# A change to a kernel

A Trainium2 kernel in Tile. Each change is traced through the code before it is run; then its result is given, and at the end why.

## The inputs

From the reference program:

~~~python
D_MODEL = 2048
BATCH = 1
SEQ = 256
DEPTH = 1
CHUNK = 64
MIX_W = D_MODEL // 2
N_BRANCH = 3
LRU_W = MIX_W
LRU_BLOCKS = 16
LRU_BW = LRU_W // LRU_BLOCKS
CONV_W = 4
LRU_C = 8.0
ATT_HEADS = 8
ATT_HD = MIX_W // ATT_HEADS
ATT_LEFT_CHUNKS = 8
ATT_BAND = (ATT_LEFT_CHUNKS + 1) * CHUNK
MAX_REL = 128
N_REL = 2 * MAX_REL + 1
SSM_W = MIX_W
SSM_GROUP = 16
SSM_G = SSM_W // SSM_GROUP
SSM_P = 64
FFN_HIDDEN = -(-8 * D_MODEL // (3 * 256)) * 256
IN_SPLITS = [LRU_W, LRU_W, MIX_W, MIX_W, MIX_W, SSM_W]
IN_W = sum(IN_SPLITS) + N_BRANCH * D_MODEL
NORM_EPS = 1e-6
MASK_VALUE = -1e30
kernel_name = "hybrid_gated_lru_chunkattn_s5_encoder"
~~~

The reference program's inputs, by name, type and shape:

~~~text
x: float32 [1, 256, 2048]
norm_mix_g: float32 [1, 2048]
w_in: float32 [1, 2048, 12288]
gate_bias: float32 [1, 3, 2048]
lru_conv_w: float32 [1, 4, 1024]
lru_conv_b: float32 [1, 1024]
lru_wa: float32 [1, 16, 64, 64]
lru_ba: float32 [1, 1024]
lru_wx: float32 [1, 16, 64, 64]
lru_bx: float32 [1, 1024]
lru_lambda: float32 [1, 1024]
attn_rel_bias: float32 [1, 8, 257]
ssm_a_re: float32 [1, 64, 64]
ssm_a_im: float32 [1, 64, 64]
ssm_b_re: float32 [1, 64, 64, 16]
ssm_b_im: float32 [1, 64, 64, 16]
ssm_c_re: float32 [1, 64, 16, 64]
ssm_c_im: float32 [1, 64, 16, 64]
ssm_d: float32 [1, 1024]
ssm_log_step: float32 [1, 64]
ssm_w_glu: float32 [1, 1024, 2048]
w_branch: float32 [1, 3, 1024, 2048]
w_out: float32 [1, 2048, 2048]
norm_ffn_g: float32 [1, 2048]
w_ffn_gate: float32 [1, 2048, 5632]
w_ffn_up: float32 [1, 2048, 5632]
w_ffn_down: float32 [1, 5632, 2048]
norm_final_g: float32 [2048]
~~~

## The kernel

This version passes the check below. Parts that the changes do not touch are left out, as marked.

~~~python
import math
from contextlib import ExitStack
import numpy as np
import concourse.bass as bass
import concourse.tile as tile
from concourse import mybir
from concourse._compat import with_exitstack
F32 = mybir.dt.float32
F32R = mybir.dt.float32r
BF16 = mybir.dt.bfloat16
I32 = mybir.dt.int32
AF = mybir.ActivationFunctionType
ALU = mybir.AluOpType
AX = mybir.AxisListType
P = 128
S = 256
D = 2048
KT = D // P
MW = 1024
HID = 5632
NH = 8
EPS = 1e-6
MASK = -1e30
UK = 2
RAWB = 4
LEAD = 5
PARTB = 3
AHEAD = 2
WARM = 9
NORM_STEP = 13
NQ = 3
FFN_ORDER = 'p0 p0 g p1 p1 u p2 p2 u g g g g u u u'
FIRST_ORDER = 'g g g u u u p0 p0 g p1 p1 g g u u u'
DOWN_ORDER = ('g g g g u u u u p0 p0 g p1 p1 u p2 p2 g g g g u u u u',
              'g g g g u u u p0 p0 g p1 p1 u g g g u u u u')
ROOM = 0.4
LO_WEIGHT = 1.22
ROOM_ACT = 1.5
W_AP = 0.2
W_MIN = 0.15
MAGIC = 12582912.0
LOG2E = 1.4426950408889634
LN2_HI = 0.693359375
LN2_LO = -2.12194440e-4
TWO_PI = 2.0 * math.pi
PI_C1 = 6.28125
PI_C2 = float(np.array([np.float32(TWO_PI - PI_C1).view(np.uint32) & np.uint32(0xFFFFF000)], np.uint32).view(np.float32)[0])
PI_C3 = float(TWO_PI - PI_C1 - PI_C2)
SIN_S = 6.283185005187988
RB_EXT = 384
C_ID = 0
C_IOTA = 128
C_BM = 384
C_CM = 386
C_HPI = 390
C_TINY = 391
C_N = 392
R_G1, R_G2, R_CW, R_CB, R_BA, R_BX, R_LAM, R_D, R_S5 = 0, 16, 32, 64, 72, 80, 88, 96, 104
R_N = 200
class Meter:
    def __init__(self, eng, load, key, weigh):
        self._eng, self._load, self._key, self._weigh = eng, load, key, weigh
    def __getattr__(self, name):
        fn = getattr(self._eng, name)
        def call(*args, **kw):
            self._load[self._key] += self._weigh(name, args, kw)
            return fn(*args, **kw)
        return call
def _free(ap):
    n = 1
    for s in ap.shape[1:]:
        n *= s
    return n
def _weigh_vec(name, args, kw):
    n = _free(args[0]) / 960.0
    per = {"tensor_scalar": 0.55, "tensor_copy": 0.8, "memset": 0.55, "tensor_tensor_scan": 2.0}.get(name, 1.0)
    if name in ("tensor_scalar", "scalar_tensor_tensor") and not isinstance(args[2], float):
        return W_AP + n
    return W_MIN + per * n
def _weigh_act():
    tables = {AF.Exp: {0}, AF.Tanh: {0, 11}, AF.Gelu_apprx_tanh: {11}, AF.Sin: {9}, AF.Sqrt: {3}}
    now = [3]
    def weigh(name, args, kw):
        if name == "dma_start":
            return 0.05
        w = 0.2 + _free(args[0]) / 1200.0
        if name == "activation":
            need = tables.get(args[2])
            if need and now[0] not in need:
                now[0] = min(need)
                w += 0.3
            if "accum_out" in kw:
                w += 0.1
        return w
    return weigh
def _weigh_pe(name, args, kw):
    n = _free(args[0])
    return 0.109 if name == "transpose" else (0.2267 if n == 512 else 0.0009 * n + 0.02)
@with_exitstack
def trunk(
    ctx: ExitStack, tc: tile.TileContext,
    x, w_in, gate_bias, attn_rel_bias, ssm_w_glu, w_branch, w_out,
    w_ffn_gate, w_ffn_up, w_ffn_down, norm_final_g, x_fm, params, lru_bd, ssm_b, ssm_c, consts, out,
):
    nc = tc.nc
    ctx.enter_context(tc.manual_schedule())
    state = {"done": 0}
    load = {"vec": 0.0, "act": 0.0, "pe": 0.0}
    vec = Meter(nc.vector, load, "vec", _weigh_vec)
    act = Meter(nc.scalar, load, "act", _weigh_act())
    pe = Meter(nc.tensor, load, "pe", _weigh_pe)
    pool = nc.gpsimd
    x, out, w_in, w_glu, w_out = x[0], out[0], w_in[0], ssm_w_glu[0], w_out[0]
    w_gate, w_up, w_down = w_ffn_gate[0], w_ffn_up[0], w_ffn_down[0]
    const = ctx.enter_context(tc.tile_pool(name="const", bufs=1))
    wp = ctx.enter_context(tc.tile_pool(name="wp", bufs=3))
    big = ctx.enter_context(tc.tile_pool(name="big", bufs=1))
    tp = ctx.enter_context(tc.tile_pool(name="tp", bufs=2))
    pm = ctx.enter_context(tc.tile_pool(name="pm", bufs=4, space=bass.MemoryType.PSUM))
    ps = ctx.enter_context(tc.tile_pool(name="ps", bufs=2, space=bass.MemoryType.PSUM))
    taken = {"sm": -9}
    def sm(name):
        taken["sm"] = state["done"]
        return ps.tile([P, 512], F32, tag="sm", name=name, bufs=2)
    def sm_free():
        while state["done"] < taken["sm"] + 1:
            yield None
    xa = big.tile([P, 2, D], F32, tag="A", name="xa")
    xf = big.tile([P, KT, S], F32, tag="B", name="xf")
    cst = const.tile([P, C_N], F32, name="cst")
    prm = const.tile([P, R_N], F32, name="prm")
    warm = tp.tile([P, 512], BF16, tag="t", name="warm")
    wsc = const.tile([P, 1], F32, name="wsc")
# ... lines 134 to 139 left out
    iota = cst[:, C_IOTA:C_IOTA + S]
    g1 = prm[:, R_G1:R_G1 + KT]
    def split(dst_hi, dst_lo, src, scale=None):
        if scale is None:
            act.copy(dst_hi, src)
            vec.tensor_sub(dst_lo, src, dst_hi.bitcast(F32))
        else:
            act.activation(dst_hi, src, AF.Identity, scale=scale)
            vec.scalar_tensor_tensor(dst_lo, src, scale, dst_hi.bitcast(F32), ALU.mult, ALU.subtract)
    def rstd_of(dst, ss, scr):
        v, t = scr[:, 0:2], scr[:, 2:4]
        vec.tensor_scalar(v, ss, 1.0 / D, EPS, ALU.mult, ALU.add)
        act.activation(t, v, AF.Sqrt)
        vec.reciprocal(dst, t)
        vec.tensor_mul(t, dst, dst)
        vec.tensor_mul(t, t, v)
        vec.tensor_scalar(t, t, -0.5, 1.5, ALU.mult, ALU.add)
        vec.tensor_mul(dst, dst, t)
    def expacc(dst, src, tmp):
# ... lines 159 to 173 left out
        yield 0
    steps = []
    raws, his, los = {}, {}, {}
    on_load, on_step, place = {}, {}, {}
    paired = {}
    late, late_pe = {}, {}
    def later(n, fn):
        late.setdefault(state["done"] + n, []).append(fn)
    def later_pe(n, fn):
        late_pe.setdefault(state["done"] + n, []).append(fn)
    def add_job(src, kt, c0, body, pre=None):
        for k0 in range(0, kt, UK):
            steps.append((src, k0, c0, body, kt, pre if k0 == 0 else None))
    def load_unit(i):
        if i >= len(steps):
            return
        if i in on_load:
            on_load[i]()
        if i in paired:
            return
        src, k0, c0 = steps[i][:3]
        raw = wp.tile([P, UK, 512], F32, tag="raw", name="raw", bufs=RAWB)
        raws[i] = raw
        if i > 1:
            nc.sync.dma_start(
                raw, src[k0 * P:(k0 + UK) * P, c0:c0 + 512].rearrange("(k p) n -> p k n", p=P))
        else:
            for kk in range(UK):
                if i == 0:
                    nc.sync.dma_start(xf[:, kk, :], x_fm[:, kk, :])
                nc.sync.dma_start(raw[:, kk, :], src[(k0 + kk) * P:(k0 + kk + 1) * P, c0:c0 + 512])
    def hi_part(i, kk=slice(None)):
        if i >= len(steps):
            return
        if i not in his:
            if i in place:
                his[i], los[i] = place[i]()
            else:
                his[i] = wp.tile([P, UK, 512], F32R, tag="hi", name="hi", bufs=PARTB)
                los[i] = wp.tile([P, UK, 512], F32R, tag="lo", name="lo", bufs=PARTB)
        if i in paired:
            paired[i].high(i)
        else:
            act.copy(his[i][:, kk, :], raws[i][:, kk, :])
    def lo_part(i, kk=slice(None)):
        if i in paired:
            paired[i].low(i)
        elif i < len(steps):
            vec.tensor_sub(los[i][:, kk, :], raws[i][:, kk, :], his[i][:, kk, :].bitcast(F32))
    def as_body(get_x, evac):
        acc = {}
        def body(i, k0, kt):
            xh, xl = get_x()
            if k0 == 0:
                for h in range(2):
                    acc[h] = pm.tile([P, 512], F32, tag="mm", name="mm")
            hi, lo = his.pop(i), los.pop(i)
            raws.pop(i)
            for kk in range(UK):
                k = k0 + kk
                for h in range(2):
                    hs = slice(h * P, (h + 1) * P)
                    pe.matmul(acc[h], xh[:, k, hs], hi[:, kk, :], start=k == 0, stop=False)
                    pe.matmul(acc[h], xl[:, k, hs], hi[:, kk, :], start=False, stop=False)
                    pe.matmul(acc[h], xh[:, k, hs], lo[:, kk, :], start=False, stop=k == kt - 1)
            if k0 + UK == kt:
                evac(dict(acc))
        return body
    xth = big.tile([P, KT, S], F32R, tag="TH", name="xth")
    xtl = big.tile([P, KT, S], F32R, tag="TL", name="xtl")
    def transpose_tokens(src, kt0, name):
        t = sm(name)
        for i in range(2):
            for h in range(2):
                pe.transpose(t[:, i * S + h * P:i * S + (h + 1) * P], src(h, kt0 + i), ident)
        return t
    def load_x(c):
        if c > 0:
            nc.sync.dma_start(xf[:, 2 * c:2 * c + 2, :], x_fm[:, 2 * c:2 * c + 2, :])
    def load_xa(i):
        h, q = divmod(i, 2)
        nc.sync.dma_start(xa[:, h, q * MW:(q + 1) * MW], x[h * P:(h + 1) * P, q * MW:(q + 1) * MW])
    def prep_x(c):
        for k in (2 * c, 2 * c + 1):
            split(xth[:, k, :], xtl[:, k, :], xf[:, k, :], g1[:, k:k + 1])
    mix = ctx.enter_context(ExitStack())
    mx = mix.enter_context(tc.tile_pool(name="mx", bufs=1))
    ss = const.tile([P, 2], F32, name="ss")
    scr = const.tile([P, 4], F32, name="scr")
    rstd = const.tile([P, 2], F32, name="rstd")
    ssx = const.tile([P, 2, 2], F32, name="ssx")
    def x_square(i):
        h, q = divmod(i, 2)
        junk = mx.tile([P, MW], F32, tag="bd", name="junk")
        act.activation(junk, xa[:, h, q * MW:(q + 1) * MW], AF.Square, accum_out=ssx[:, h, q:q + 1])
        if i == 3:
            vec.tensor_reduce(ss, ssx, AX.X, ALU.add)
            rstd_of(rstd, ss, scr)
    u = mx.tile([P, NH, S], F32, name="u")
    yt = {}
    O_LX, O_LG, O_Q, O_K, O_V, O_U, O_G = 0, 1024, 2048, 3072, 4096, 5120, 6144
    ready = set()
    def proj_job(off, evac, pre=None):
        def when_normed(acc):
            later(max(1, NORM_STEP + 1 - state["done"]), lambda: evac(acc))
        add_job(w_in, KT, off, as_body(lambda: (xth, xtl), when_normed), pre)
    def fm_evac(name, dst):
        def evac(acc):
            t = tp.tile([P, 2, 512], F32, tag="t", name="tm")
            for h in range(2):
                act.activation(t[:, h, :], acc[h], AF.Identity, scale=rstd[:, h:h + 1])
            def turn():
                for m in (0, 2):
                    tt = transpose_tokens(lambda h, k: t[:, h, k * P:(k + 1) * P], m, "fm_ps")
                    later(1, lambda m=m, tt=tt: act.copy(dst(m), tt.rearrange("p (k s) -> p k s", k=2)))
                later(2, lambda: ready.add(name))
            later_pe(1, turn)
        return evac
    for hf in range(2):
        proj_job(O_U + hf * 512, fm_evac(f"u{hf}", lambda m, hf=hf: u[:, 4 * hf + m:4 * hf + m + 2, :]))
    lru = {}
    def lru_dst(hf, i):
        def dst(m):
            if (hf, i) not in lru:
                lru[hf, i] = mx.tile([P, 4, S + 3], F32, tag="m4", name=("xp", "gt")[i], bufs=5)
                if i == 0:
                    pool.memset(lru[hf, i][:, :, 0:3], 0.0)
            t = lru[hf, i]
            return t[:, m:m + 2, 3:] if i == 0 else t[:, m:m + 2, :S]
        return dst
    for hf in range(2):
        proj_job(O_LX + hf * 512, fm_evac(f"lx{hf}", lru_dst(hf, 0)))
        proj_job(O_LG + hf * 512, fm_evac(f"lg{hf}", lru_dst(hf, 1)))
    merged = {}
    gb = {}
    def gate_jobs(br):
        def bias():
            if br == 0:
                merged[0] = big.tile([P, 2, D], F32, tag="B", name="merged")
                gb[br] = merged[0]
            else:
                gb[br] = big.tile([P, 2, D], F32, tag="A", name=f"gb{br}")
            act.dma_start(gb[br][:, 0, :], gate_bias[0, br].partition_broadcast(P))
        def pre():
            later_pe(3, bias)
        for n in range(4):
            cs = slice(n * 512, (n + 1) * 512)
            def evac(acc, cs=cs):
                g = gb[br]
                for h in (1, 0):
                    vec.scalar_tensor_tensor(g[:, h, cs], acc[h], rstd[:, h:h + 1], g[:, 0, cs], ALU.mult, ALU.add)
                def squash():
                    for h in range(2):
                        act.activation(g[:, h, cs], g[:, h, cs], AF.Tanh, scale=0.5)
                later(1, squash)
            proj_job(O_G + br * D + n * 512, evac, pre if n == 0 else None)
    def branch_jobs(br, need):
        for n in range(4):
            cs = slice(n * 512, (n + 1) * 512)
            pre = (lambda: drain(need)) if n == 0 else None
            get = lambda: yt[br]
            tg = {}
            if br == 2:
                def evac_glu(acc, tg=tg):
                    def do():
                        t = tp.tile([P, 2, 512], F32, tag="t", name="tg")
                        for h in range(2):
                            act.activation(t[:, h, :], acc[h], AF.Tanh, scale=0.5)
                        tg[0] = t
                    later(1, do)
                add_job(w_glu, NH, n * 512, as_body(get, evac_glu), pre)
                pre = None
            def evac(acc, n=n, cs=cs, tg=tg):
                def do():
                    g, m = gb[br], merged[0]
                    for h in range(2):
                        if br == 0:
                            vec.scalar_tensor_tensor(m[:, h, cs], m[:, h, cs], 1.0, acc[h], ALU.add, ALU.mult)
                        elif br == 1:
                            vec.scalar_tensor_tensor(g[:, h, cs], g[:, h, cs], 1.0, acc[h], ALU.add, ALU.mult)
                            vec.tensor_add(m[:, h, cs], m[:, h, cs], g[:, h, cs])
                        else:
                            t = tg[0]
                            vec.scalar_tensor_tensor(t[:, h, :], t[:, h, :], 1.0, acc[h], ALU.add, ALU.mult)
                            vec.scalar_tensor_tensor(t[:, h, :], g[:, h, cs], 1.0, t[:, h, :], ALU.add, ALU.mult)
                            vec.scalar_tensor_tensor(m[:, h, cs], t[:, h, :], 0.5, m[:, h, cs], ALU.mult, ALU.add)
                    if br == 1 and n == 3:
                        ready.add("br1")
                    if br == 2:
                        later_pe(1, lambda: merged_transposes(n))
                later(1, do)
            add_job(w_branch[0, br], NH, n * 512, as_body(get, evac), pre)
    mt = {}
    def merged_transposes(n):
        if n == 0:
            mt[0] = (big.tile([P, KT, S], F32R, tag="TH", name="mth"), big.tile([P, KT, S], F32R, tag="TL", name="mtl"))
        mh, ml = mt[0]
        for k0 in (4 * n, 4 * n + 2):
            t = transpose_tokens(lambda h, k: merged[0][:, h, k * P:(k + 1) * P], k0, "mt_ps")
            v = t.rearrange("p (k s) -> p k s", k=2)
            later(1, lambda k0=k0, v=v: split(mh[:, k0:k0 + 2, :], ml[:, k0:k0 + 2, :], v))
    gate_jobs(0)
    branch_jobs(0, "lru")
    qkv = {}
    def qkv_dst(nm, hf):
        def dst(m):
            if (nm, hf) not in qkv:
                qkv[nm, hf] = mx.tile([P, 4, S], F32, tag="m4", name=nm, bufs=5)
            return qkv[nm, hf][:, m:m + 2, :]
        return dst
    for hf in range(2):
        for nm, off in (("q", O_Q), ("k", O_K)):
            proj_job(off + hf * 512, fm_evac(f"{nm}{hf}", qkv_dst(nm, hf)))
        def evac_v(acc, hf=hf):
            qkv["v", hf] = mx.tile([P, 2, 512], F32, tag="m4", name="v", bufs=5)
            for h in range(2):
                act.activation(qkv["v", hf][:, h, :], acc[h], AF.Identity, scale=rstd[:, h:h + 1])
            later(1, lambda: ready.add(f"v{hf}"))
# ... lines 392 to 396 left out
    def gen_lru():
        lam = prm[:, R_LAM:R_LAM + 8]
        lp = const.tile([P, 9, 8], F32, name="lp")
        ab, e, s, s2, pl, sp2, sp4n, hba, hbx = (lp[:, i, :] for i in range(9))
        vec.scalar_tensor_tensor(ab, lam, -1.0, lam, ALU.mult, ALU.min)
        yield from expacc(e, ab, const.tile([P, 4, 8], F32, name="ea"))
# ... lines 403 to 419 left out
        lt = big.tile([P, 4, 4, S], F32, tag="A", name="lt")
        for hf in range(2):
            bd = mx.tile([P, 2, 4, P], F32, tag="bd", name="bd")
            act.dma_start(bd, lru_bd[:, hf])
            while not (f"lx{hf}" in ready and f"lg{hf}" in ready):
                yield None
            xp, gt = lru[hf, 0], lru[hf, 1]
            gt = gt[:, :, :S]
            xc = mx.tile([P, 4, S + 3], F32, tag="m4", name="xc", bufs=5)[:, :, :S]
# ... lines 429 to 436 left out
                def col(r):
                    return prm[:, r + j:r + j + 1]
# ... lines 439 to 488 left out
            if hf == 0:
                while "s5prep" not in ready:
                    yield None
                yt[0] = tuple(mx.tile([P, NH, S], F32R, tag=f"y{i}", name=f"ya{i}") for i in range(2))
# ... lines 493 to 496 left out
    def gen_att():
        while "q0" not in ready:
            yield None
        rbs = mx.tile([NH, RB_EXT], F32, tag="pt", name="rbs", bufs=2)
# ... lines 501 to 508 left out
        for hf in range(2):
            bt = mx.tile([P, 2, 4, P], F32, tag="bd", name="bt")
# ... lines 511 to 517 left out
            if first:
                yt[1] = tuple(mx.tile([P, NH, S], F32R, tag=f"y{i}", name=f"yb{i}") for i in range(2))
                first = False
            q, k, v = (qkv[n, hf] for n in "qkv")
            for pr in range(2):
                s = mx.tile([P, 2, 384], F32, tag="s", name="s")
                st = mx.tile([P, 3, 2, 2], F32, tag="st", name="st", bufs=2)
# ... lines 525 to 566 left out
                for i in range(2):
                    pt = mx.tile([P, 384], F32, tag="pt", name="pt", bufs=2)
# ... lines 569 to 583 left out
                for i in range(2):
                    h = 4 * hf + 2 * pr + i
                    split(yt[1][0][:, h, :], yt[1][1][:, h, :], ops[i][:, :S])
                yield 1
    hpi = cst[:, C_HPI:C_HPI + 1]
    s5 = {"tab": 0, "rot": 0, "bc": -1, "bu": {}, "tabs": {}, "y": 0}
    sbc, sbu = (tc.dram_tile([2, NH, P, S], F32R, name=f"s5_{n}") for n in "bu")
    def to_scratch(dst, b0, src):
        st = mx.tile([P, 2, 2, S], F32R, tag="T2", name="stage")
        act.copy(st[:, 0], src)
        yield 0
        vec.tensor_sub(st[:, 1], src, st[:, 0].bitcast(F32))
        yield 1
        for i in range(2):
            pool.dma_start(dst[i, b0:b0 + 2].rearrange("b p s -> p b s"), st[:, i])
        yield 1
    def load_bc(b):
        bc = mx.tile([P, 2, 4, S], F32R, tag="bc", name="bc")
        for i, src, order in ((0, sbc, (0, 0, 1)), (1, sbu, (0, 1, 0))):
            for k, part in enumerate(order):
                pool.dma_start(bc[32 * k:32 * k + 32, i], src[part, b].rearrange("(j p) s -> p j s", p=32))
        return bc
    def gen_s5():
        ci = mx.tile([P, 2, 32, 16], F32, tag="y0", name="s5ci")
        bt = mx.tile([P, NH, S], F32, tag="y1", name="s5bt")
        act.dma_start(ci, ssm_c)
        act.dma_start(bt, ssm_b)
        sp = mx.tile([P, 11, 32], F32, name="s5par")
# ... lines 612 to 614 left out
        tmp = mx.tile([P, 4, 32], F32, tag="T1", name="eb", bufs=2)
# ... lines 616 to 651 left out
        tmp = mx.tile([P, 2, 32, 16], F32, tag="bc", name="s5ct")
        co = mx.tile([P, 2, 32, 16], F32, name="s5co")
# ... lines 654 to 681 left out
        for b in range(NH):
            ct = mx.tile([P, 2, 4, 2, 16], F32, tag="ct", name="ct")
# ... lines 684 to 688 left out
            for sb in range(2):
                s = 2 * b + sb
                while not (s in s5["bu"] and s in s5["tabs"]):
                    yield None
                pt = s5["bu"].pop(s)
# ... lines 694 to 696 left out
                t1 = mx.tile([P, 2, 512], F32, tag="T1", name="t1", bufs=2)
                t2 = mx.tile([P, 2, 512], F32, tag="T2", name="t2")
# ... lines 699 to 727 left out
            s5["y"] = b + 1
            yield 0
    def gen_tab():
        while "mag" not in s5:
            yield None
        yield 1
        for s in range(16):
            while s5["tab"] < s - 1:
                yield None
            cs_ = mx.tile([P, 2, S], F32, tag="cs", name="cs", bufs=2)
            q = mx.tile([P, 2, S], F32, tag="sn", name="sn", bufs=2)
            mg = mx.tile([P, 2, S], F32, tag="mg", name="mg", bufs=2)
            for i in range(2):
                act.activation(mg[:, i, :], iota, AF.Identity, scale=0.0, bias=s5["mag"][:, 2 * s + i:2 * s + i + 1])
                act.activation(q[:, i, :], iota, AF.Identity, scale=s5["f"][:, 2 * s + i:2 * s + i + 1])
            yield 1
            pool.memset(mg[:, :, 0:1], 0.0)
            vec.tensor_scalar(cs_, q, MAGIC, None, ALU.add)
            vec.scalar_tensor_tensor(q, cs_, MAGIC, q, ALU.subtract, ALU.subtract)
            yield 1
            act.activation(cs_, q, AF.Abs)
            act.activation(q, q, AF.Sin, scale=-SIN_S)
            act.activation(cs_, cs_, AF.Sin, bias=hpi, scale=-SIN_S)
            s5["tabs"][s] = (cs_, q, mg)
            yield 1
    def gen_bu():
        bc = s5["load"]
        for s in range(16):
            b, sb = divmod(s, 2)
            if s > 0:
                while s5["rot"] < s:
                    yield None
                yield 1
            pt = ps.tile([P, 2, 512], F32, tag="bu", name="bu", bufs=1)
            for i in range(2):
                jj = 2 * sb + i
                for r in range(2):
                    pe.matmul(pt[:, r, i * S:(i + 1) * S], bc[:96, 0, jj, r * P:(r + 1) * P], bc[:96, 1, jj, :],
                              start=True, stop=True)
            yield 1
            s5["bu"][s] = pt
            if sb == 1 and b < 7:
                yield 1
                while f"u{(b + 1) // 4}s" not in ready:
                    yield None
                bc = load_bc(b + 1)
                yield 4
    def gen_yc():
        while "br1" not in ready:
            yield None
        yield 1
        yt[2] = tuple(mx.tile([P, NH, S], F32R, tag=f"y{i}", name=f"yc{i}") for i in range(2))
        for b in range(0, NH, 2):
            while s5["y"] < b + 2:
                yield None
            yield 1
            act.activation(u[:, b:b + 2], u[:, b:b + 2], AF.Gelu_apprx_tanh)
            act.copy(yt[2][0][:, b:b + 2], u[:, b:b + 2])
            yield 0
            vec.tensor_sub(yt[2][1][:, b:b + 2], u[:, b:b + 2], yt[2][0][:, b:b + 2].bitcast(F32))
            yield 0
    ORDER = ("bu", "tab", "lru", "att", "s5", "yc")
    bgs = {"tab": gen_tab(), "lru": gen_lru(), "att": gen_att(), "s5": gen_s5(), "yc": gen_yc()}
    held = {}
    def bg_turn(end):
        while load["vec"] + LO_WEIGHT < end + ROOM and load["act"] < end + ROOM_ACT:
            for name in ORDER:
                if name not in bgs or held.get(name, 0) > state["done"]:
                    continue
                h = next(bgs[name], "end")
                if h == "end":
                    del bgs[name]
                elif h is None or h > 0:
                    held[name] = state["done"] + (h or 1)
                if h is not None:
                    break
            else:
                return
    def drain(name):
        names = {"lru": ("lru",), "att": ("att",), "s5": ("s5", "tab", "bu", "yc")}[name]
        while any(n in bgs for n in names):
            taken["sm"] = -9
            for n in ORDER:
                if n in names and n in bgs and next(bgs[n], "end") == "end":
                    del bgs[n]
    for c in range(8):
        on_load[c] = lambda c=c: load_x(c)
    for i in range(4):
        on_load[8 + i] = lambda i=i: load_xa(i)
        on_step[NORM_STEP - 3 + i] = lambda i=i: x_square(i)
    def load_params():
        nc.sync.dma_start(cst, consts)
        nc.sync.dma_start(prm[:, R_G2:], params[:, R_G2:])
    on_load[12] = load_params
    fx = {}
    ss4 = const.tile([P, 2, 4], F32, name="ss4")
    rstd2 = const.tile([P, 2], F32, name="rstd2")
    def after_mix():
        mix.close()
        fp = ctx.enter_context(tc.tile_pool(name="fp", bufs=1))
        fx["fp"] = fp
        fx["h2"] = tuple(fp.tile([P, KT, S], F32R, tag=t, name=t) for t in ("h2h", "h2l"))
        def residual():
            fx["x2"] = big.tile([P, 2, D], F32, tag="A", name="x2")
            act.dma_start(fx["x2"], x.rearrange("(h p) d -> p h d", p=P))
        later_pe(2, residual)
    def left_sums(k0, t):
        h2h, h2l = fx["h2"]
        if k0 == 0:
            fx["sum"] = big.tile([P, NQ + 1, 2, 4, P], F32R, tag="B", name="lsum")
            fx["acc"] = fx["fp"].tile([P, 2, 512], F32, name="acc")
        w = tp.tile([P, 2, 512], F32, tag="t", name="lw")
        a = w[:, 0, :].rearrange("p (k s) -> p k s", k=2)
        sf = w[:, 1, :].rearrange("p (i s) -> p i s", i=4)
        for i in range(2):
            act.activation(a[:, i], t[:, i * S:(i + 1) * S], AF.Identity, scale=prm[:, R_G2 + k0 + i:R_G2 + k0 + i + 1])
        a11, a21, a12, a22 = a[:, 0, :P], a[:, 0, P:], a[:, 1, :P], a[:, 1, P:]
        def sums():
            act.copy(h2h[:, k0:k0 + 2, :], a)
            vec.tensor_add(sf[:, 0], a21, a22)
            vec.tensor_sub(sf[:, 1], sf[:, 0], a11)
            vec.tensor_sub(sf[:, 2], a11, a21)
            vec.tensor_sub(sf[:, 3], a12, sf[:, 1])
            def low():
                act.copy(fx["sum"][:, k0 // 2, 0], sf)
                vec.tensor_sub(h2l[:, k0:k0 + 2, :], a, h2h[:, k0:k0 + 2, :].bitcast(F32))
                vec.tensor_sub(fx["sum"][:, k0 // 2, 1], sf, fx["sum"][:, k0 // 2, 0].bitcast(F32))
            later(1, low)
        later(1, sums)
    for n in range(4):
        cs = slice(n * 512, (n + 1) * 512)
        def evac_out(acc, n=n, cs=cs):
            def add():
                x2 = fx["x2"]
                for h in range(2):
                    vec.scalar_tensor_tensor(x2[:, h, cs], acc[h], 0.5, x2[:, h, cs], ALU.mult, ALU.add)
                later(1, square)
                later_pe(1, turn)
            def square():
                sq = tp.tile([P, 2, 512], F32, tag="t", name="sq")
                for h in range(2):
                    act.activation(sq[:, h, :], fx["x2"][:, h, cs], AF.Square, accum_out=ss4[:, h, n:n + 1])
                if n == 3:
                    def norm():
                        vec.tensor_reduce(ss, ss4, AX.X, ALU.add)
                        rstd_of(rstd2, ss, scr)
                    later(1, norm)
            def turn():
                for k0 in (4 * n, 4 * n + 2):
                    t = transpose_tokens(lambda h, k: fx["x2"][:, h, k * P:(k + 1) * P], k0, "h2_ps")
                    def parts(k0=k0, t=t):
                        h2h, h2l = fx["h2"]
                        if k0 < 2 * NQ:
                            left_sums(k0, t)
                            return
                        for i in range(2):
                            split(h2h[:, k0 + i, :], h2l[:, k0 + i, :], t[:, i * S:(i + 1) * S],
                                  prm[:, R_G2 + k0 + i:R_G2 + k0 + i + 1])
                    later(1, parts)
            later(1, add)
        add_job(w_out, KT, n * 512, as_body(lambda: mt[0], evac_out), after_mix if n == 0 else None)
    sq3 = const.tile([P, 2, 4], F32, name="sq3")
    at = {}
    parts = ((0, 6), (6, 11))
    def load_gain():
        fx["gf"] = big.tile([P, 2, D], F32, tag="B", name="gf")
        act.dma_start(fx["gf"][:, 0, :], norm_final_g.partition_broadcast(P))
    class Pair:
        def __init__(self, b, p, q, ends):
            self.b, self.p, self.q, self.ends = b, p, q, ends
        def load(self, i):
            if "raw" not in fx:
                fx["raw"] = big.tile([P, 2, 4, 512], F32, tag="TL", name="praw")
                fx["mixed"] = big.tile([P, 2, 2, 2, 512], F32R, tag="TH", name="pmix")
            if not hasattr(self, "raw"):
                self.first = i
                fx["turns"] = fx.get("turns", 0) + 1
                self.raw = fx["raw"][:, fx["turns"] % 2]
            two = i - self.first
            for j, col in enumerate((0, 1) if two == 0 else (1, 0)):
                src, c0 = self.b["cols"][col]
                k = 2 * self.p + two
                nc.sync.dma_start(self.raw[:, 2 * two + j, :], src[k * P:(k + 1) * P, c0:c0 + 512])
        def mix(self, i):
            if i == self.first:
                self.t = [tp.tile([P, 2, 512], F32, tag="t", name="mix")]
                vec.tensor_sub(self.t[0], self.raw[:, 1:3], self.raw[:, 0:2])
        def high(self, i):
            mixed, raw = fx["mixed"], self.raw
            if i == self.first:
                act.copy(mixed[:, 0, 0], self.t[0])
                act.copy(his[i][:, 0, :], raw[:, 0])
            else:
                act.copy(mixed[:, 1, 0], self.t[1])
                act.copy(his[i], raw[:, 2:4])
        def low(self, i):
            mixed, raw = fx["mixed"], self.raw
            if i == self.first:
                t = tp.tile([P, 2, 512], F32, tag="t", name="mix")
                self.t.append(t)
                vec.tensor_sub(t[:, 0], raw[:, 2], self.t[0][:, 0])
                vec.tensor_sub(t[:, 1], raw[:, 3], t[:, 0])
                vec.tensor_sub(mixed[:, 0, 1], self.t[0], mixed[:, 0, 0].bitcast(F32))
                vec.tensor_sub(los[i][:, 0, :], raw[:, 0], his[i][:, 0, :].bitcast(F32))
            else:
                vec.tensor_sub(mixed[:, 1, 1], self.t[1], mixed[:, 1, 0].bitcast(F32))
                vec.tensor_sub(los[i], raw[:, 2:4], his[i].bitcast(F32))
        def body(self, i, k0, kt):
            b, p = self.b, self.p
            mixed = fx["mixed"]
            hi, lo = his.pop(i), los.pop(i)
            def x(kk, h):
                return tuple(t[:, 2 * p + kk, h * P:(h + 1) * P] for t in b["x"]())
            def s(j):
                lsum = b["sums"](p)
                return tuple(lsum[:, e, j] for e in range(2))
            def m(t, j):
                return tuple(mixed[:, t, e, j] for e in range(2))
            if i == self.first:
                if self.q == 0:
                    b["p5"], b["p1"] = sm("p5"), sm("p1")
                    b["p67"] = ps.tile([P, 2, 512], F32, tag="bu", name="p67", bufs=1)
# ... lines 950 to 955 left out
            for j, (acc, (xh, xl), (wh, wl)) in enumerate(todo):
# ... lines 957 to 960 left out
                pe.matmul(acc, xl, wh, start=False, stop=False)
                pe.matmul(acc, xh, wl, start=False, stop=bool(alone and self.ends))
    def accs(b):
        if "d" not in b:
            t = [pm.tile([P, 512], F32, tag="mm", name="mm") for _ in range(4)]
            b["d"], b["open"] = [t[0], t[2], t[1], t[3]], set()
        return b["d"]
    def opens(b, c):
        if c in b["open"]:
            return False
        b["open"].add(c)
        return True
    def seven_block(order, kt, cols, get_x, get_sums, sums, done, pre):
        b = {"cols": cols, "x": get_x, "sums": get_sums}
        order = order.split()
        pairs = sorted({o for o in order if o[0] == "p"})
        after = max(i for i, o in enumerate(order) if o[0] == "p") + 1
# ... lines 978 to 980 left out
        def classic(col, final):
            def body(i, k0, kt):
# ... lines 983 to 985 left out
                d = accs(b)
                for kk in range(UK):
                    k = k0 + kk
                    for h in range(2):
                        acc = d[2 * h + col]
                        hs = slice(h * P, (h + 1) * P)
                        pe.matmul(acc, xh[:, k, hs], hi[:, kk, :], start=opens(b, 2 * h + col), stop=False)
                        pe.matmul(acc, xl[:, k, hs], hi[:, kk, :], start=False, stop=False)
                        pe.matmul(acc, xh[:, k, hs], lo[:, kk, :], start=False, stop=final and kk == UK - 1)
                if final:
                    later(1, lambda: done[col](b))
            return body
        def begin():
            for m, fn in enumerate(sums):
                later(after + m, lambda fn=fn: fn(b))
            pre(b)
        for i, o in enumerate(order):
            first = begin if i == 0 else None
            if o[0] == "p":
                if order[:i].count(o) == 0:
                    q = pairs.index(o)
                    pair = Pair(b, q, q, q == len(pairs) - 1)
                paired[len(steps)] = pair
                steps.append((None, 0, 0, pair.body, kt, first))
            else:
                col = "gu".index(o)
                src, c0 = cols[col]
                steps.append((src, nxt[col], c0, classic(col, i == last[o]), kt, first))
                nxt[col] += 2
    def sum1(b):
        t, u = fx["fp"].tile([P, 2, 512], F32, tag="sg", name="sg", bufs=2), fx["acc"]
        b["sg"] = t
        act.copy(t[:, 0], b["p1"])
        vec.tensor_add(u[:, 0], t[:, 0], b["p67"][:, 0])
    def sum2(b):
        t, u = b["sg"], fx["acc"]
        vec.tensor_add(t[:, 1], u[:, 0], b["p67"][:, 1])
        vec.tensor_add(u[:, 0], u[:, 0], b["p5"])
    def sum3(b):
        vec.tensor_add(fx["acc"][:, 1], b["sg"][:, 1], b["p5"])
    def ffn_block(part, n, n0, n1):
        def silu(b):
            t = b["sg"]
            for h in range(2):
                vec.tensor_add(t[:, h, :], t[:, h, :], b["d"][2 * h])
                act.activation(t[:, h, :], t[:, h, :], AF.Silu, scale=rstd2[:, h:h + 1])
        def product(b):
            t, u = b["sg"], fx["acc"]
            for h in range(2):
                vec.tensor_add(u[:, h, :], u[:, h, :], b["d"][2 * h + 1])
            for h in range(2):
                vec.scalar_tensor_tensor(t[:, h, :], u[:, h, :], rstd2[:, h:h + 1], t[:, h, :], ALU.mult, ALU.mult)
            fx["turn"] = lambda k0s=(0, 2): turn(b, k0s)
            if n == n1 - 1:
                later_pe(1, fx.pop("turn"))
        def turn(b, k0s):
            kb = 4 * (n - n0)
            if part not in at:
                at[part] = tuple(fx["fp"].tile([P, 24, S], F32R, tag=f"at{i}", name=f"at{i}") for i in range(2))
            for k0 in k0s:
                tt = transpose_tokens(lambda h, k: b["sg"][:, h, k * P:(k + 1) * P], k0, "at_ps")
                v = tt.rearrange("p (k s) -> p k s", k=2)
                ks = slice(kb + k0, kb + k0 + 2)
                later(1, lambda ks=ks, v=v: split(at[part][0][:, ks, :], at[part][1][:, ks, :], v))
        def pre(b):
            def turns():
                t = fx.pop("turn", None)
                if t is not None:
                    t((0,))
                    later_pe(1, lambda: t((2,)))
            later_pe(b["after"] + 2, turns)
        seven_block(FIRST_ORDER if n == 0 else FFN_ORDER, KT, [(w_gate, n * 512), (w_up, n * 512)],
                    lambda: fx["h2"], lambda p: fx["sum"][:, p], (sum1, sum2, sum3), (silu, product), pre)
    def down_block(part, c, n0, n1):
        src = w_down[n0 * 512:n1 * 512]
        order = DOWN_ORDER[part]
        n_pairs = len({o for o in order.split() if o[0] == "p"})
        cg, cu = (slice((c + i) * 512, (c + i + 1) * 512) for i in range(2))
        def sum_a(b):
            x2, u = fx["x2"], fx["acc"]
            act.copy(u[:, 0], b["p1"])
            vec.tensor_add(x2[:, 0, cg], x2[:, 0, cg], u[:, 0])
            vec.tensor_add(u[:, 0], u[:, 0], b["p67"][:, 0])
        def sum_b(b):
            x2, u = fx["x2"], fx["acc"]
            vec.tensor_add(u[:, 1], u[:, 0], b["p67"][:, 1])
            vec.tensor_add(x2[:, 1, cg], x2[:, 1, cg], u[:, 1])
        def sum_c(b):
            u = fx["acc"]
            for h in range(2):
                vec.tensor_add(u[:, h], u[:, h], b["p5"])
        def sum_d(b):
            vec.tensor_add(fx["x2"][:, :, cu], fx["x2"][:, :, cu], fx["acc"])
        def done(col):
            def fn(b):
                x2 = fx["x2"]
                cs = (cg, cu)[col]
                for h in range(2):
                    vec.tensor_add(x2[:, h, cs], x2[:, h, cs], b["d"][2 * h + col])
                if part == 1:
                    later(1, lambda: square_down(c + col))
            return fn
        def left(p):
            ah, al = at[part]
            w = tp.tile([P, 2, 512], F32, tag="t", name="lw")
# ... lines 1091 to 1099 left out
            def low():
                if p < 2:
                    t = fx["fp"].tile([P, 2, 4, P], F32R, tag="sg", name="dsum", bufs=2)
                else:
                    t = fx["sum"][:, NQ]
                dsum[part, p] = t
                act.copy(t[:, 0], sf)
                vec.tensor_sub(t[:, 1], sf, t[:, 0].bitcast(F32))
            later(1, low)
        def pre(b):
            if c == 0:
                for p in range(n_pairs):
                    later(1 + p, lambda p=p: left(p))
                if part == 1:
                    later_pe(2, load_gain)
# ... lines 1115 to 1117 left out
    def square_down(c):
        x2 = fx["x2"]
        cs = slice(c * 512, (c + 1) * 512)
        sq = tp.tile([P, 2, 512], F32, tag="t", name="sq")
        for h in range(2):
            act.activation(sq[:, h, :], x2[:, h, cs], AF.Square, accum_out=sq3[:, h, c:c + 1])
        def scale():
            for h in range(2):
                vec.tensor_mul(x2[:, h, cs], x2[:, h, cs], fx["gf"][:, 0, cs])
                if c == 2:
                    vec.tensor_reduce(sq3[:, h, 3:4], sq3[:, h, 0:3], AX.X, ALU.add)
                    vec.tensor_scalar(sq3[:, h, 3:4], sq3[:, h, 3:4], 1.0 / D, EPS, ALU.mult, ALU.add)
        later(1, scale)
    for part, (n0, n1) in enumerate(parts):
        for n in range(n0, n1):
            ffn_block(part, n, n0, n1)
        src, kt = w_down[n0 * 512:n1 * 512], 4 * (n1 - n0)
        down_block(part, 0, n0, n1)
        if part == 0:
            down_block(part, 2, n0, n1)
        else:
            def evac_down(acc):
                def add():
                    x2 = fx["x2"]
                    for h in range(2):
                        vec.tensor_add(x2[:, h, 1024:1536], x2[:, h, 1024:1536], acc[h])
                    later(1, lambda: square_down(2))
                later(1, add)
            add_job(src, kt, 1024, as_body(lambda: at[1], evac_down))
    rstd3 = const.tile([P, 2], F32, name="rstd3")
    scr3 = const.tile([P, 2, 4], F32, name="scr3")
    kept = []
    n_res = 8 // UK
    base = len(steps)
    def resident(i):
        q = i // n_res
        if i % n_res == 0:
            pool_, tags = ((big, ("TH", "TL")), (fx["fp"], ("h2h", "h2l")))[q]
            kept.append(tuple(pool_.tile([P, 8, 512], F32R, tag=t, name="res") for t in tags))
        return tuple(t[:, (i % n_res) * UK:(i % n_res + 1) * UK, :] for t in kept[q])
    for i in range(2 * n_res):
        place[base + i] = lambda i=i: resident(i)
    units = []
    cs3 = slice(1536, 2048)
    def finish(h, acc):
        x2 = fx["x2"]
        xv = x2[:, h, cs3]
        sq = tp.tile([P, 2, 512], F32, tag="t", name="sq")
        v, t, w, v2 = (scr3[:, h, i:i + 1] for i in range(4))
        fin = tp.tile([P, 512], F32, tag="t", name="fin")
        for q, vq in ((0, v), (1, v2)):
            qs = slice(q * S, (q + 1) * S)
            vec.tensor_add(xv[:, qs], xv[:, qs], acc[:, qs])
            act.activation(sq[:, 0, qs], xv[:, qs], AF.Square, accum_out=vq)
        vec.tensor_scalar(t, v, 1.0 / D, sq3[:, h, 3:4], ALU.mult, ALU.add)
        vec.tensor_mul(fin[:, :S], xv[:, :S], fx["gf"][:, 0, 1536:1536 + S])
        vec.scalar_tensor_tensor(v, v2, 1.0 / D, t, ALU.mult, ALU.add)
        act.activation(t, v, AF.Sqrt)
        vec.tensor_mul(fin[:, S:], xv[:, S:], fx["gf"][:, 0, 1536 + S:2048])
        r = rstd3[:, h:h + 1]
        vec.reciprocal(r, t)
        vec.scalar_tensor_tensor(w, r, v, r, ALU.mult, ALU.mult)
        vec.tensor_scalar(w, w, -0.5, 1.5, ALU.mult, ALU.add)
        vec.tensor_mul(r, r, w)
        o = out[h * P:(h + 1) * P, :]
        for on_act, xs, c0 in ((False, x2[:, h, :512], 0), (True, x2[:, h, 1024:1536], 1024),
                               (False, x2[:, h, 512:1024], 512), (True, fin, 1536)):
            if on_act:
                act.activation(xs, xs, AF.Identity, scale=r)
            else:
                vec.tensor_scalar(xs, xs, r, None, ALU.mult)
            nc.sync.dma_start(o[:, c0:c0 + 512], xs)
    def last_body(i, k0, kt):
        ah, al = at[1]
        n0 = len(units)
        units.extend((his[i][:, kk, :], los[i][:, kk, :]) for kk in range(UK))
        todo = [(0, k) for k in range(n0, len(units))]
        if len(units) == kt:
            todo += [(1, k) for k in range(kt)]
        for h, k in todo:
            if k == 0:
                last_acc[h] = pm.tile([P, 512], F32, tag="mm", name="mm")
            hi, lo = units[k]
            hs = slice(h * P, (h + 1) * P)
            pe.matmul(last_acc[h], ah[:, k, hs], hi, start=k == 0, stop=False)
            pe.matmul(last_acc[h], al[:, k, hs], hi, start=False, stop=False)
            pe.matmul(last_acc[h], ah[:, k, hs], lo, start=False, stop=k == kt - 1)
            if k == kt - 1:
                finish(h, last_acc[h])
    last_acc = {}
    add_job(src, kt, 1536, last_body, lambda: act.activation(wsc, cst[:, C_HPI:C_HPI + 1], AF.Sqrt))
    nc.sync.dma_start(prm[:, :R_G2], params[:, :R_G2])
    act.activation(wsc, wsc, AF.Sqrt)
    for i in range(LEAD):
        load_unit(i)
    for i in range(AHEAD):
        for kk in range(UK):
            k = UK * i + kk
            split(xth[:, k, :], xtl[:, k, :], xf[:, k, :], g1[:, k:k + 1])
            hi_part(i, kk)
            lo_part(i, kk)
    for d in range(len(steps)):
        state["done"] = d
        src, k0, c0, body, kt, pre = steps[d]
        for key in ("vec", "act"):
            load[key] = max(load[key], load["pe"])
        load_unit(d + LEAD)
        if d + LEAD + 1 in paired:
            paired[d + LEAD + 1].load(d + LEAD + 1)
        if d + AHEAD < 8:
            prep_x(d + AHEAD)
        hi_part(d + AHEAD)
        if pre is not None:
            pre()
        if d in on_step:
            on_step[d]()
        for fn in late.pop(d, ()):
            fn()
        body(d, k0, kt)
        for fn in late_pe.pop(d, ()):
            fn()
        if d > NORM_STEP:
            bg_turn(load["pe"])
        lo_part(d + AHEAD)
        if d + AHEAD + 1 in paired:
            paired[d + AHEAD + 1].mix(d + AHEAD + 1)
_INS = ["x", "w_in", "gate_bias", "attn_rel_bias", "ssm_w_glu", "w_branch", "w_out",
        "w_ffn_gate", "w_ffn_up", "w_ffn_down", "norm_final_g"]
def _laid_out(inp):
    cols = lambda a: np.asarray(a).reshape(-1, P).T
    step = np.repeat(np.asarray(inp["ssm_log_step"])[0].reshape(32, 2), 64, axis=1)
    params = np.concatenate([cols(a) for a in (
        inp["norm_mix_g"], inp["norm_ffn_g"], inp["lru_conv_w"], inp["lru_conv_b"], inp["lru_ba"], inp["lru_bx"],
        inp["lru_lambda"], inp["ssm_d"], inp["ssm_a_re"], inp["ssm_a_im"], step)], axis=1)
    bd = np.zeros((2, 64, 2, 2, 4, 2, 64), np.float32)
    for i, w in enumerate((inp["lru_wa"], inp["lru_wx"])):
        w = np.asarray(w)[0].reshape(2, 4, 2, 64, 64)
        for e in range(2):
            bd[e, :, :, i, :, e, :] = w[:, :, e].transpose(2, 0, 1, 3)
    ssm_b = np.zeros((8, 4, 2, 16, 2, 2, 64), np.float32)
    ssm_c = np.zeros((2, 64, 2, 32, 16), np.float32)
    for i in range(2):
        b = np.asarray(inp[("ssm_b_re", "ssm_b_im")[i]])[0].reshape(8, 4, 2, 64, 16)
        c = np.asarray(inp[("ssm_c_re", "ssm_c_im")[i]])[0].reshape(32, 2, 16, 64)
        for g in range(2):
            ssm_b[:, :, g, :, i, g, :] = b[:, :, g].transpose(0, 1, 3, 2)
            ssm_c[g, :, i] = c[:, g].transpose(2, 0, 1)
    ssm_b = ssm_b.reshape(8, P, S).transpose(1, 0, 2)
    x_fm = np.asarray(inp["x"])[0].T.reshape(KT, P, S).transpose(1, 0, 2)
    return {"x_fm": x_fm, "params": params, "lru_bd": bd.reshape(P, 2, 2, 4, P), "ssm_b": ssm_b,
            "ssm_c": ssm_c.reshape(P, 2, 32, 16), "consts": _consts()}
def _consts():
    c = np.zeros((P, C_N), np.float32)
    c[:, C_ID:C_ID + P] = np.eye(P, dtype=np.float32)
    c[:, C_IOTA:C_IOTA + S] = np.arange(S, dtype=np.float32) - S // 2
    p = np.arange(P)
    for g in range(2):
        c[:, C_BM + g] = p // 64 == g
        c[:, C_CM + g] = (p // 16) % 2 == g
        c[:, C_CM + 2 + g] = -((p // 16) % 2 == g).astype(np.float32)
    c[:, C_HPI] = math.pi / 2
    c[:, C_TINY] = 1e-34
    return c
def kernel(**inputs):
    import concourse.bacc as _bacc
    import concourse.tile as _tile
    from concourse.bass_utils import run_bass_kernel_spmd as _run
    nc = _bacc.Bacc("TRN2", target_bir_lowering=False, num_devices=1)
    arrays, args = {}, []
    extra = _laid_out(inputs)
    for name in _INS + list(extra):
        a = np.ascontiguousarray(extra[name] if name in extra else inputs[name])
        arrays[f"in_{name}"] = a
        args.append(nc.dram_tensor(f"in_{name}", a.shape, mybir.dt.from_np(a.dtype), kind="ExternalInput").ap())
    args.append(nc.dram_tensor("out_0", (1, S, D), F32, kind="ExternalOutput").ap())
    with _tile.TileContext(nc, schedule_with_timeline_sim=True) as tc:
        trunk(tc, *args)
    r = _run(nc, [arrays], core_ids=[0])
    return r.results[0]["out_0"]
~~~

## The check

Each version is built for the chip and then run in the instruction-level simulator with its race detector on. The run must end, and the outputs must be finite and agree with the reference within bounds. A version can fail by a data race, a semaphore race, a deadlock, NaN or inf, wrong values, a read of memory that it has not written, or a refusal by the build. The simulator fills memory that was never written with NaN and refuses most reads of bytes that still belong to an earlier tile. Tile gives a tile its slot at its first write; tiles of one tag take their slots in the order in which the code first writes them, while other ready work may be reordered; a deadlock over slots is found when the kernel is built. The race detector takes semaphore waits and drains, with what follows from them, as order. Queue order serves between TensorE's matmuls and transposes, except in the row-tile case below; on another engine it does not order a compute instruction's write after an earlier compute instruction's read, whatever the distance. It also counts as data races, when nothing orders them, two engines on one PSUM bank and 32-partition quadrant, reads included; two matmuls from different row tiles of one tiling mode into one bank and quadrant; and two Pool instructions in which different Q7 cores both read or both write the same 16 partitions, the cores being counted from each operand's start partition. A wait on an engine's compute instruction covers its earlier compute instructions. Most reads of SBUF or PSUM bytes last written under another tensor's name are refused, padding included.

## Change 1, to the kernel above

~~~diff
--- before.py
+++ after.py
@@ -28,6 +28,7 @@
 AHEAD = 2
 WARM = 9
 NORM_STEP = 13
+LOAD_XA = 7
 NQ = 3
 FFN_ORDER = 'p0 p0 g p1 p1 u p2 p2 u g g g g u u u'
 FIRST_ORDER = 'g g g u u u p0 p0 g p1 p1 g g u u u'
@@ -291,6 +292,8 @@
         return evac
     for hf in range(2):
         proj_job(O_U + hf * 512, fm_evac(f"u{hf}", lambda m, hf=hf: u[:, 4 * hf + m:4 * hf + m + 2, :]))
+    half = KT // UK
+    steps[:] = [steps[i % 2 * half + i // 2] for i in range(2 * half)]
     lru = {}
     def lru_dst(hf, i):
         def dst(m):
@@ -811,14 +814,14 @@
                 if n in names and n in bgs and next(bgs[n], "end") == "end":
                     del bgs[n]
     for c in range(8):
-        on_load[c] = lambda c=c: load_x(c)
+        on_load[2 * c] = lambda c=c: load_x(c)
     for i in range(4):
-        on_load[8 + i] = lambda i=i: load_xa(i)
+        on_load[LOAD_XA + i] = lambda i=i: load_xa(i)
         on_step[NORM_STEP - 3 + i] = lambda i=i: x_square(i)
     def load_params():
         nc.sync.dma_start(cst, consts)
         nc.sync.dma_start(prm[:, R_G2:], params[:, R_G2:])
-    on_load[12] = load_params
+    on_load[LOAD_XA + 4] = load_params
     fx = {}
     ss4 = const.tile([P, 2, 4], F32, name="ss4")
     rstd2 = const.tile([P, 2], F32, name="rstd2")
@@ -1212,8 +1215,8 @@
         load_unit(i)
     for i in range(AHEAD):
         for kk in range(UK):
-            k = UK * i + kk
-            split(xth[:, k, :], xtl[:, k, :], xf[:, k, :], g1[:, k:k + 1])
+            if i == 0:
+                split(xth[:, kk, :], xtl[:, kk, :], xf[:, kk, :], g1[:, kk:kk + 1])
             hi_part(i, kk)
             lo_part(i, kk)
     for d in range(len(steps)):
@@ -1224,8 +1227,8 @@
         load_unit(d + LEAD)
         if d + LEAD + 1 in paired:
             paired[d + LEAD + 1].load(d + LEAD + 1)
-        if d + AHEAD < 8:
-            prep_x(d + AHEAD)
+        if d + AHEAD < 16 and (d + AHEAD) % 2 == 0:
+            prep_x((d + AHEAD) // 2)
         hi_part(d + AHEAD)
         if pre is not None:
             pre()
~~~

### Trace

1. The hunks in diff order.
- `LOAD_XA = 7`: a new constant.
- `half = KT // UK` and `steps[:] = [...]`: permutes the steps present at that point, those of the two O_U jobs. It touches when the PSUM tag "mm" tiles open.
- `on_load[2 * c]`: moves the loads of `xf` to even keys.
- `on_load[LOAD_XA + i]`: moves the four loads of `xa` from keys 8 to 11 to keys 7 to 10.
- `on_load[LOAD_XA + 4]`: moves `load_params` from key 12 to key 11.
- The prologue: `split` runs only for i == 0, on `xf[:, 0:2, :]`. `hi_part` and `lo_part` still run for both units.
- The main loop: `prep_x((d + AHEAD) // 2)` on even `d + AHEAD` below 16.

2. The permutation. KT = 16 and UK = 2, so half = 8 and each job adds eight steps. Only the loop `for hf in range(2): proj_job(O_U + hf * 512, ...)` has added steps so far, 16 in all. i=0 takes old 0 (job 0, k0=0). i=1 takes old 8 (job 1, k0=0). i=7 takes old 11 (job 1, k0=6). i=14 takes old 7 (job 0, k0=14), and i=15 takes old 15. It is a bijection. `load_unit`, `hi_part` and `body` all index by the new position and read k0 from the tuple, so weights and x slices agree, and `pre` is None throughout.

3. Do the PSUM accumulators suffice? Each `as_body` owns its `acc`. Step 0 writes two "mm" tiles, step 1 two more, and the pool has `bufs=4`. The next job opens at step 16. Job 0 ends at step 14, where `later(max(1, NORM_STEP + 1 - state["done"]), ...)` gives max(1, 0) = 1, so its evacuation is written at step 15. Job 1 ends at 15 and is evacuated at 16, ahead of `body(16)`. The third job reuses job 0's slots, whose readers are already written. Each accumulator is its own bank-sized tile, so interleaving opens no second group inside a bank; the Trainium skill (PSUM page) makes the clearing by `first_mm` a matter of one bank and its quadrants. This closes without a cycle.

4. Is `rstd` ready for the evacuation at 15? `on_step[NORM_STEP - 3 + i]` gives 10, 11, 12 and 13, and `x_square(3)` at 13 writes `rstd`. That is before step 15 in the code, and Tile tracks the dependence.

5. The "t" tiles have two slots: `warm`, then tm at 15, then tm at 16. The transposes run at 16 and 17 through `later_pe(1, turn)`. The two "sm" tiles from 16 are copied at 17 in the `late` section, before the turn of 17 writes the next ones. The order is consistent.

6. The first trips of the loads and preparations. The prologue calls `load_unit(0..4)`. Key 0 runs `load_x(0)`, which does nothing, while `load_unit(0)` itself writes `xf[:, 0, :]` and `xf[:, 1, :]`. Key 2 writes `xf[:, 2:4]` and key 4 writes `xf[:, 4:6]`. The prologue split reads chunks 0 and 1 of `xf`, which are written. `hi_part(1, kk)` and `lo_part(1, kk)` read raw unit 1, loaded by the `else` branch. At d=0, `prep_x(1)` reads 2:4. At d=2, `prep_x(2)` reads 4:6. At d=4, `prep_x(3)` reads 6:8, whose key 6 ran at d=1. These are covered.

7. The middle trips: are all eight x keys intact? The first loop assigns keys 0, 2, 4, 6, 8, 10, 12 and 14. The second loop then assigns `on_load[LOAD_XA + i]`: keys 7, 8, 9 and 10. `on_load` is a plain dict (`on_load, on_step, place = {}, {}, {}`) holding one function per key. Key 8 therefore changes from `load_x(4)` to `load_xa(1)`, and key 10 from `load_x(5)` to `load_xa(3)`. In the version before, the keys were 0 to 7, 8 to 11 and 12, with no overlap.

8. Does anything else write the lost pieces? `load_x(4)` would write `xf[:, 8:10, :]` and `load_x(5)` would write `xf[:, 10:12, :]`. The only other printed writer of `xf` is the i == 0 branch of `load_unit`, which covers indices 0 and 1. Lines 134 to 139 are left out; no write of these slices is visible, and none is assumed. `load_unit` calls `on_load[i]()` once, so at d=3 (i=8) only `load_xa(1)` runs, and at d=5 (i=10) only `load_xa(3)`.

9. Who reads them? At d=6, `d + AHEAD` is 8, so `prep_x(4)` runs `split(xth[:, k, :], xtl[:, k, :], xf[:, k, :], g1[:, k:k + 1])` for k = 8 and 9. At d=8, `prep_x(5)` does so for k = 10 and 11. `act.activation(dst_hi, src, AF.Identity, scale=scale)` reads 256 fp32 per partition of `xf` that no DMA wrote. `xf` is the first tile of tag "B", so these bytes are not a leftover of a known tile of that tag; they are unwritten and hold the simulator's NaN fill. Without a stop there, `xth` and `xtl` would carry NaN into every projection from `body(8)` on, whose k0 is 8.

10. The last trips. Key 12 (`load_x(6)`, d=7) serves `prep_x(6)` at d=10. Key 14 (`load_x(7)`, d=9) serves `prep_x(7)` at d=12. Both survive, and `body(14)` reads k = 14 and 15 as prepared.

11. The moved `xa` and parameter loads. `load_xa` at d = 2 to 5 precedes the squares at 10 to 13. `load_params` under key 11 runs at d=6, before the transposes at 16 that need `ident` and before the background work after step 13. Key 11 collides with nothing, since x keys are even. The engines of the moved instructions do not change.

12. Weighing. The interleaving, the banks and the norm timing hold. The dict collision is certain on every schedule: two of the eight loads of `xf` are never emitted, and the read at d=6 meets unwritten memory. The same fault could surface as a NaN message, but its first event is the read of bytes never written. The forecast is a failure by that read.

Verdict before the run: it reads memory that it has not written, or goes out of bounds (chance of passing: 2 in 100).

### Result

The version read memory that it had not written, or went out of bounds.

~~~text
RuntimeError: Attempt to read data for sbuf tensor xf_76 (id: 7) accessed memory that's uninitialized
~~~

## Trying a fix

Step 7 names the fault: keys 8 and 10 lose `load_x(4)` and `load_x(5)`. The message's `xf_76` is `xf`, whose slices 8:12 no DMA writes. Odd keys for `xa` avoid this, but then 11 collides with `load_params`, which must move to 15.

~~~diff
--- before.py
+++ after.py
@@ -817,10 +817,10 @@
         on_load[2 * c] = lambda c=c: load_x(c)
     for i in range(4):
-        on_load[LOAD_XA + i] = lambda i=i: load_xa(i)
+        on_load[LOAD_XA + 2 * i] = lambda i=i: load_xa(i)
         on_step[NORM_STEP - 3 + i] = lambda i=i: x_square(i)
     def load_params():
         nc.sync.dma_start(cst, consts)
         nc.sync.dma_start(prm[:, R_G2:], params[:, R_G2:])
-    on_load[LOAD_XA + 4] = load_params
+    on_load[LOAD_XA + 8] = load_params
     fx = {}
     ss4 = const.tile([P, 2, 4], F32, name="ss4")
~~~

All thirteen keys now differ: x on 0 to 14 even, `xa` on 7, 9, 11 and 13, the parameters on 15. `xa` is loaded at d = 2, 4, 6 and 8, before its squares at 10 to 13; `load_params` at d = 10 precedes background work at 14 and transposes at 16. The remaining risk is a fault hidden so far: the interleaving shifts the evacuations and the metered background turns, part of which is left out. A pass is likely. Chance of passing: 87 in 100.

The patched version passed the check.

The run confirms that the distinct keys let the permuted steps and the sparser x loads pass; it was not run on a chip. The patch cures the fault: `load_x(4)` and `load_x(5)` are emitted again, and its lines write no wait. It gives up part of the change: the last `load_xa` moves from d=5 to d=8 (before the change d=6), and `load_params` from d=6 to d=10 (before it d=7). No hunk was tested alone.

## Why change 1 failed

The deciding rule comes from the code: a second assignment to a key of `on_load` drops the first function, and nothing reports it. The kernel before the change was protected by disjoint ranges: x on 0 to 7, `xa` on 8 to 11, the parameters on 12. On a chip (not run) the unwritten slices would hold whatever SBUF had before, and every projection contracts over them, so the output would be wrong.

The trace in hindsight. The forecast was right, by the true cause. Step 7 decided it, with steps 8 and 9 for the missing writer and the first reader. Step 8 met left-out lines and assumed no write in them; the message is consistent with that. The patched version keeps the permuted `steps` and `NORM_STEP = 13`, so the interleaved accumulators and the norm timing of steps 3 to 5 pass the check together with it.

To carry over. When a change restrides the keys of a dict of scheduled actions, write out every key that each loop and each single assignment sets, and look for a repeat. For each load that a later assignment replaces, find the first read of its slice.
